# A change to a kernel

A Trainium2 kernel in raw Bass. Each change is traced through the code before it is run; then its result is given, and at the end why.

## The inputs

From the reference program:

~~~python
D_MODEL = 1024
BATCH = 1
SEQ = 256
DEPTH = 1
DEC_BATCH = 8
DEC_SEQ = 8
PAST_LEN = 2048
PAGE_SIZE = 128
SSD_D_INNER = D_MODEL
SSD_HEADDIM = 64
SSD_HEADS = SSD_D_INNER // SSD_HEADDIM
SSD_GROUPS = 2
SSD_STATE = 128
SSD_CONV = 4
SSD_CHUNK = 128
SSD_CONV_DIM = SSD_D_INNER + 2 * SSD_GROUPS * SSD_STATE
S5_WIDTH = D_MODEL
S5_GROUP = 16
S5_GROUPS = S5_WIDTH // S5_GROUP
S5_STATE = 64
IN_PROJ_SPLITS = (
    SSD_D_INNER,
    SSD_D_INNER + SSD_CONV_DIM,
    SSD_D_INNER + SSD_CONV_DIM + SSD_HEADS,
    SSD_D_INNER + SSD_CONV_DIM + SSD_HEADS + S5_WIDTH,
    SSD_D_INNER + SSD_CONV_DIM + SSD_HEADS + S5_WIDTH + D_MODEL,
)
IN_PROJ_DIM = SSD_D_INNER + SSD_CONV_DIM + SSD_HEADS + S5_WIDTH + 2 * D_MODEL
MEM_LEN = 256
MEM_HEADS = 4
MEM_HEAD_DIM = D_MODEL // MEM_HEADS
MOE_GROUPS = 4
MOE_EXPERTS_PER_GROUP = 8
MOE_TOP_K = 2
MOE_D_FF = D_MODEL // 2
NORM_EPS = 1e-6
kernel_name = 'hybrid_ssd_s5_memxattn_hmoe_step'
~~~

The reference program's inputs, by name, type and shape:

~~~text
x_prompt: float32 [1, 256, 1024]
x_sample: float32 [8, 8, 1024]
state_conv: float32 [1, 8, 3, 1536]
state_ssd: float32 [1, 8, 16, 64, 128]
state_s5_re: float32 [1, 8, 64, 64]
state_s5_im: float32 [1, 8, 64, 64]
cache_mem_k: float32 [1, 8, 256, 4, 256]
cache_mem_v: float32 [1, 8, 256, 4, 256]
mem_prompt: float32 [1, 256, 1024]
norm_mix_g: float32 [1, 1024]
w_in: float32 [1, 1024, 5648]
conv_w: float32 [1, 4, 1536]
conv_b: float32 [1, 1536]
ssd_dt_bias: float32 [1, 16]
ssd_a_log: float32 [1, 16]
ssd_d: float32 [1, 16]
ssd_norm_g: float32 [1, 1024]
w_ssd_branch: float32 [1, 1024, 1024]
s5_lambda_re: float32 [1, 64, 64]
s5_lambda_im: float32 [1, 64, 64]
s5_log_step: float32 [1, 64]
s5_b_re: float32 [1, 64, 64, 16]
s5_b_im: float32 [1, 64, 64, 16]
s5_c_re: float32 [1, 64, 16, 64]
s5_c_im: float32 [1, 64, 16, 64]
s5_d: float32 [1, 1024]
w_glu: float32 [1, 1024, 2048]
b_glu: float32 [1, 2048]
w_mix_out: float32 [1, 1024, 1024]
norm_mem_q_g: float32 [1, 1024]
norm_mem_kv_g: float32 [1, 1024]
w_mem_q: float32 [1, 1024, 1024]
w_mem_k: float32 [1, 1024, 1024]
w_mem_v: float32 [1, 1024, 1024]
w_mem_o: float32 [1, 1024, 1024]
norm_ffn_g: float32 [1, 1024]
w_router_group: float32 [1, 1024, 4]
b_router_group: float32 [1, 4]
w_router_expert: float32 [1, 1024, 32]
b_router_expert: float32 [1, 32]
w_exp_gate: float32 [1, 4, 8, 1024, 512]
w_exp_up: float32 [1, 4, 8, 1024, 512]
w_exp_down: float32 [1, 4, 8, 512, 1024]
norm_final_g: float32 [1024]
~~~

## The kernel

This version passes the check below. Parts that the changes do not touch are left out, as marked.

~~~python
from contextlib import ExitStack
import concourse.bass as bass
from concourse import mybir
F32 = mybir.dt.float32
F32R = mybir.dt.float32r
I32 = mybir.dt.int32
ACT = mybir.ActivationFunctionType
ALU = mybir.AluOpType
AX = mybir.AxisListType
P = 128
D = 1024
KT = D // P
NP, NS = 256, 64
T = NP + NS
NB, LS = 8, 8
ROWS = (128, 128, 64)
NC = 3
# ... lines 18 to 24 left out
NG, NE, TOPF = 4, 8, 512
EPS = 1e-6
TWO_PI = 6.283185307179586
PI = 3.1415925
BLK = 512
CH = 2048
RAW = 6
PAIR = 4
# ... lines 33 to 38 stand in the diff
COL = {"z": 0, "xbc": D, "dt": D + CD, "u5": D + CD + HEADS, "ga": D + CD + HEADS + D, "gb": D + CD + HEADS + 2 * D}
V_MIX, V_SSD, V_Q, V_KV, V_FFN, V_D5, V_GLU, V_CW, V_CB = 0, 8, 16, 24, 32, 40, 48, 64, 112
BLOCKS = (
    [(f"u5{i}", "w_in", COL["u5"] + BLK * i) for i in range(2)]
    + [(f"xbc{i}", "w_in", COL["xbc"] + BLK * i) for i in range(3)]
    + [(f"mk{i}", "w_mem_k", BLK * i) for i in range(2)]
    + [(f"mv{i}", "w_mem_v", BLK * i) for i in range(2)]
    + [(f"z{i}", "w_in", COL["z"] + BLK * i) for i in range(2)]
    + [(f"ga{i}", "w_in", COL["ga"] + BLK * i) for i in range(2)]
    + [(f"sb{i}", "w_ssd_branch", BLK * i) for i in range(2)]
    + [(f"gb{i}", "w_in", COL["gb"] + BLK * i) for i in range(2)]
    + [("gv0", "w_glu", 0), ("gg0", "w_glu", D), ("gv1", "w_glu", BLK), ("gg1", "w_glu", D + BLK)]
    + [(f"mx{i}", "w_mix_out", BLK * i) for i in range(2)]
    + [(f"q{i}", "w_mem_q", BLK * i) for i in range(2)]
    + [(f"o{i}", "w_mem_o", BLK * i) for i in range(2)]
)
BIDX = {b[0]: n for n, b in enumerate(BLOCKS)}
SPLIT0 = BIDX["z0"]
# ... lines 57 to 67 left out
def plan():
# ... lines 69 to 108 left out
    for b in range(NB):
# ... lines 110 to 113 left out
        j.append(f"sp{b}")
# ... lines 115 to 119 left out
PLAN = plan()
RB = 6
BANK = {job: (n % RB, n // RB) for n, job in enumerate(PLAN)}
assert len(BANK) == len(PLAN)
LAST = {f"{kind}{i}": f"{kind}{4 * i + 3}" for kind, n in (("u5", 2), ("xbc", 3), ("mk", 2)) for i in range(n)}
LAST.update({f"mv{i}": f"mv{2 * i + 1}" for i in range(2)})
SEMS = (
    "ld_par ld_x ld_mem ld_small ld_s5 ld_st0 ld_st1 ld_st2 ld_st3 ld_k0 ld_k1 ld_v0 ld_v1 ld_h ld_fin "
    "dve act pool consts rows ss var rs0 xn s5w s5c s5par bx cx inj "
# ... lines 129 to 135 stand in the diff
    ctx = ExitStack()
    with ctx:
        def sb(name, shape, dt=F32):
            return ctx.enter_context(nc.sbuf_tensor(name, shape, dt))
        def sem(name):
            return ctx.enter_context(nc.semaphore(name))
        ring_at = (nc.sbuf_base + 31) // 32 * 32
        ring = sb("ring", [P, RING * 4096])
        work_at = (nc.sbuf_base + 31) // 32 * 32
        work = sb("work", [P, 23820])
        def rounded(name, at, cols):
            return nc.alloc_sbuf_tensor_at(name, [P, cols], F32R, offset=at)
        usplit = rounded("usplit", ring_at + 4 * STAT_SLOTS * 4096, 4 * CH)
        ops = {at: rounded(f"ops{at}", work_at + 4 * at, KT * T) for at in (0, 2560, 9216, 13056, 15360, 15616, 18176)}
        wsplit = rounded("wsplit", ring_at, PAIR * 2 * CH)
        xsplit = rounded("xsplit", work_at + 4 * 9984, 2 * D)
        hsplit = rounded("hsplit", work_at + 4 * 14080, 4 * TOPF)
        slots = [ring[:, 4096 * i:4096 * (i + 1)] for i in range(RING)]
        def w(at, *dims):
            n = 1
            for d in dims:
                n *= d
            v = work[:, at:at + n]
            return view(v, dims)
        def r(at, *dims):
# ... lines 161 to 163 left out
            at += STAT_SLOTS * 4096
            return view(ring[:, at:at + n], dims)
# ... lines 166 to 174 left out
        before = sb("before", [P, P])
# ... lines 176 to 190 left out
        wr = sb("wr", [P, KT, NG + NG * NE])
        rbias = sb("rbias", [P, NG + NG * NE])
# ... lines 193 to 202 left out
        comb = sb("comb", [P, NC, NE])
        np_i = sb("np_i", [P, 1], I32)
        cg = sb("cg", [P, NG * NE])
        psum = [ctx.enter_context(nc.psum_tensor(f"bank{i}", [P, 512], F32)) for i in range(8)]
# ... lines 207 to 210 left out
        raw_in = [sem(f"raw_in{i}") for i in range(RAW)]
        def bank(job):
            return psum[BANK[job][0]]
        def got(eng, job):
            b, turn = BANK[job]
            eng.wait_ge(full[b], turn + 1)
        def done(eng, job):
            b, turn = BANK[job]
            eng.wait_ge(free[b], turn + 1)
# ... lines 220 to 224 left out
        def unit_of(name, half=0):
            return 2 * (BIDX[name] - SPLIT0) + half
        block = ctx.enter_context(nc.Block())
        xt = r(0, NC, D)
# ... lines 229 to 231 left out
        vm = w(7168, 2, D)
        xn = [w(5120, D), w(6144, D)]
        st_nat = w(7168, 2, 2, P)
        cv_nat = w(7680, CD)
        memraw = w(9216, 2, D)
        junk = w(11264, D)
# ... lines 238 to 267 left out
        kout = w(13056, 2, D)
        s5out = w(15104, 6, P)
        ncout = w(16128, CD)
        xdt = r(0, NC, D)
        wx = r(3072, NC, D)
# ... lines 273 to 275 left out
        s0T = r(11264, D)
        hl = r(8192, D)
# ... lines 278 to 295 left out
        h = w(20736, NC, D)
        uhi = [usplit[:, 2 * CH * i:2 * CH * i + CH].rearrange("p (k n) -> p k n", k=KT) for i in range(2)]
        ulo = [usplit[:, 2 * CH * i + CH:2 * CH * (i + 1)].rearrange("p (k n) -> p k n", k=KT) for i in range(2)]
        def op(at):
            return view(ops[at][:, :], (KT, T))
# ... lines 301 to 306 left out
        hn = w(17920, D)
        hn2T = w(0, KT, T)
        qT = w(2560, KT, T)
        kv = [w(9216, 2, 2, D), view(slots[5], (2, 2, D))]
        kbT = [w(13312, KT, MEM), w(5120, KT, MEM)]
        aoT = w(15360, KT, T)
        pr = [w(18944, MEM), w(17920, MEM)]
        pT = [w(19200, 2, P), w(18176, 2, P)]
        oS = w(19456, MEM)
        att = w(19712, 2, 4)
        tn = w(0, NC, D)
# ... lines 318 to 324 stand in the diff
        sil = [w(12032 + 512 * i, TOPF) for i in range(2)]
# ... lines 326 to 332 stand in the diff
        rt = w(18176, 24, NC, NE)
        rtl = w(18176 + 576, NC, NG + NG * NE)
        rte = w(18176 + 704, NC, NG * NE)
        gfin = w(0, D)
        fy = [w(1024 + 1024 * i, D) for i in range(2)]
        def wblock(name, c0):
            return a[name][0][:, c0:c0 + BLK].rearrange("(k p) n -> p k n", p=P)
        def blk(name):
            return slots[BIDX[name] % STAT_SLOTS].rearrange("p (k n) -> p k n", k=KT)
# ... lines 342 to 356 left out
        def _(sp):
            sp.dma_start(xt[:, 0:2, :], a["x_prompt"][0].rearrange("(c p) d -> p c d", p=P)).then_inc(s["ld_x"], 16)
            sp.dma_start(xt[0:NS, 2, :], a["x_sample"].rearrange("b l d -> (b l) d")).then_inc(s["ld_x"], 16)
            def load_block(n):
                name, weight, c0 = BLOCKS[n]
                m = n - STAT_SLOTS
                if m >= SPLIT0:
                    sp.wait_ge(s["wlo"], 2 * (m - SPLIT0) + 2)
                elif m >= 0:
# ... lines 366 to 375 stand in the diff
            for t in range(KT):
                if t == 2:
                    sp.wait_ge(s["out_s5"], 96)
                    sp.wait_ge(s["out_cv"], 32)
                if t >= 4:
                    sp.wait_ge(s[f"out_st{t % 4}"], 16 * (t // 4))
                sp.dma_start(hbuf[t % 4], a["state_ssd"][0].rearrange("b (t h) p n -> t (h p) b n", h=2)[t]).then_inc(
                    s[f"ld_st{t % 4}"], 16)
            for n in range(BIDX["ga1"], len(BLOCKS)):
                load_block(n)
                if BLOCKS[n][0] == "gb1":
                    sp.wait_ge(s["yn"], KT)
                    sp.dma_start(h[:, 0:2, :], a["x_prompt"][0].rearrange("(c p) d -> p c d", p=P)).then_inc(s["ld_h"], 16)
                    sp.dma_start(h[0:NS, 2, :], a["x_sample"].rearrange("b l d -> (b l) d")).then_inc(s["ld_h"], 16)
            sp.wait_ge(s["glu_used"], KT)
            sp.wait_ge(s["out_hl"], 16)
            for i in range(4):
                sp.wait_ge(s[f"out_st{i}"], 32)
            for b in range(NB):
                for i, (name, short) in enumerate((("cache_mem_k", "k"), ("cache_mem_v", "v"))):
                    if b >= 2:
                        if i == 0:
                            got(sp, f"kt{b - 2}3")
                        else:
# ... lines 400 to 424 stand in the diff
        def _(pool):
            n = [0]
            def q(ins):
                n[0] += 1
                ins.then_inc(s["pool"], 1)
                pool.wait_ge(s["pool"], n[0])
            def keep(v, pattern, base, cm, fill, op=ALU.is_ge):
                q(pool.affine_select(out=v, in_=v, compare_op=op, fill=fill, base=base, pattern=pattern,
# ... lines 433 to 438 left out
            q(pool.iota(iota[:, :], pattern=[[1, P]], base=0, channel_multiplier=0, allow_small_or_imprecise_dtypes=True))
# ... lines 440 to 456 left out
            def tables(oc):
# ... lines 458 to 465 left out
                for k in range(1, 6):
                    m = 2 ** k
                    new, old = tb[:, :, :, m:2 * m], tb[:, :, :, 0:m]
                    er = e[:, k, 0, js].unsqueeze(1).unsqueeze(3).to_broadcast([P, 2, 4, m])
                    ei = e[:, k, 1, js].unsqueeze(1).unsqueeze(3).to_broadcast([P, 2, 4, m])
                    pool.tensor_tensor(new, old, er, ALU.mult)
                    q(pool.tensor_tensor(tabtmp[:, :, :, 0:m], old, ei, ALU.mult))
                    pool.tensor_tensor(new[:, 0], new[:, 0], tabtmp[:, 1, :, 0:m], ALU.subtract)
                    q(pool.tensor_tensor(new[:, 1], new[:, 1], tabtmp[:, 0, :, 0:m], ALU.add))
                for ri in range(2):
                    ins = pool.tensor_copy(tb[:, ri, :, NP:T].rearrange("p j (b l) -> p j b l", b=NB),
                                           tb[:, ri, :, 0:LS].unsqueeze(2).to_broadcast([P, 4, NB, LS]))
# ... lines 478 to 480 left out
            for st in range(NST):
# ... lines 482 to 493 left out
                pool.tensor_tensor(sbuf[st % 3][:, 0], n1[:, 0], n2[:, 1], ALU.subtract)
# ... lines 495 to 504 left out
            for ri, part in enumerate(("re", "im")):
                pool.dma_start(o[part + "p"].rearrange("l b (s h) n -> (l b s) (h n)", h=2),
                               s5out[0:NST, ri]).then_inc(s["out_s5"], 16)
                for k in range(2):
                    pool.dma_start(o[part + "s"].rearrange("l b (s h) n -> (l b s) (h n)", h=2)[P * k:P * (k + 1)],
# ... lines 510 to 520 left out
            for c in range(NC):
                pool.wait_ge(s["fy"], c + 1)
                if c < 2:
                    pool.dma_start(o["yp"][0, P * c:P * (c + 1)], fy[c % 2]).then_inc(s[f"out_y{c}"], 16)
                else:
                    pool.dma_start(o["ys"].rearrange("b l d -> (b l) d"), fy[c % 2][0:NS]).then_inc(s["out_y2"], 16)
# ... lines 527 to 530 left out
        def _(act):
# ... lines 532 to 536 left out
            def rows(dst, src, sem_):
                act.dma_start(dst, src).then_inc(s[sem_], 16)
            for at, name in ((V_MIX, "norm_mix_g"), (V_SSD, "ssd_norm_g"), (V_Q, "norm_mem_q_g"), (V_KV, "norm_mem_kv_g"),
                             (V_FFN, "norm_ffn_g"), (V_D5, "s5_d"), (V_GLU, "b_glu")):
                k = a[name].shape[1] // P
                rows(vecrow[at:at + k], a[name][0].rearrange("(k p) -> k p", p=P), "ld_par")
            rows(vecrow[V_CW:V_CB], a["conv_w"][0].rearrange("t (k p) -> (t k) p", p=P), "ld_par")
            rows(vecrow[V_CB:124], a["conv_b"][0].rearrange("(k p) -> k p", p=P), "ld_par")
            rows(lamrow[0:NST, 0], a["s5_lambda_re"][0].rearrange("(s h) n -> s (h n)", h=2), "ld_par")
            rows(lamrow[0:NST, 1], a["s5_lambda_im"][0].rearrange("(s h) n -> s (h n)", h=2), "ld_par")
            rows(lsrow[0:NST], a["s5_log_step"][0].rearrange("(s h) -> s h", h=2), "ld_par")
            rows(dd8[0:KT], a["ssd_d"][0].rearrange("(s h) -> s h", h=2), "ld_par")
            for ri, name in enumerate(("s5_b_re", "s5_b_im")):
                rows(bnat[:, ri], a[name][0].rearrange("(s h) n k -> (h n) s k", h=2), "ld_s5")
            for ri, name in enumerate(("s5_c_re", "s5_c_im")):
                rows(cnat[:, ri], a[name][0].rearrange("(t i) k n -> (i k) t n", i=8), "ld_s5")
            for ri, name in enumerate(("state_s5_re", "state_s5_im")):
# ... lines 554 to 561 left out
            rows(rbias[:, NG:], a["b_router_expert"].to_broadcast([P, NG * NE]), "ld_small")
# ... lines 563 to 610 left out
            def conv_silu(m):
# ... lines 612 to 614 left out
                src = v[:, 256:344].rearrange("p (b l) -> p b l", b=NB)[:, :, 3:11]
                act.activation(xcT[:, m, NP:T].rearrange("p (b l) -> p b l", b=NB), src, ACT.Silu).then_inc(s["xc"], 1)
# ... lines 617 to 696 left out
            def split_unit(u):
                if u < UNITS:
# ... lines 699 to 702 left out
                    act.activation(uhi[u % 2], unit_raw(u), ACT.Copy).then_inc(s["whi"], 1)
# ... lines 704 to 722 left out
            for m in range(KT):
                if m % 2 == 0:
                    split_unit(unit_of("ga0") + m // 2 + 1)
# ... lines 726 to 803 left out
            exps(8, psum[6])
            for b in range(NB):
                if b < NB - 1:
                    keys(b + 1)
                got(act, f"sp{b}")
# ... lines 809 to 812 left out
                emptied(act.activation(pT[b % 2].rearrange("p m l -> p (m l)"), bank(f"sp{b}")[:, 0:256], ACT.Copy), f"sp{b}")
                if b < NB - 1:
                    exps(8 + b + 1, psum[6])
                if b == 1:
                    done(act, "ao13")
                    act.activation(ao_hi[:, :, 0:NP], aoT[:, :, 0:NP], ACT.Copy).then_inc(s["ao_hi"], 1)
            done(act, f"ot{NB - 1}")
            act.activation(ao_hi[:, :, NP:T], aoT[:, :, NP:T], ACT.Copy).then_inc(s["ao_hi"], 1)
            for i in range(1, 4):
                split_unit(unit_of("o0") + i + 1)
# ... lines 823 to 828 stand in the diff
            act.activation(rt[:, 12, :, 0:1], rt[:, 11, :, 0:1], ACT.Exp).then_inc(s["rt_e"], 1)
            npass = load_passes(act)
            with act.Fori(0, npass) as rr:
                for k in range(KT):
                    act.wait_ge(s["gx_full"], rr * 13 + k + 1)
                    act.activation(xg[:, :, k], psum[k % 4][:, :].rearrange("p (g l) -> p g l", g=NG), ACT.Copy,
                                   scale=vec[:, V_FFN + k:V_FFN + k + 1]).then_inc(s["gx_free"], 1)
                for g in range(NG):
                    act.wait_ge(s["gx_full"], rr * 13 + KT + g + 1)
# ... lines 838 to 867 stand in the diff
        @block.tensor
        def _(pe):
            at = [0]
            def take(job):
                assert PLAN[at[0]] == job, (PLAN[at[0]], job)
                at[0] += 1
                b, turn = BANK[job]
                if turn:
                    pe.wait_ge(free[b], turn)
                return psum[b]
# ... lines 878 to 881 left out
            def have(block_):
                k = BIDX[block_]
                pe.wait_ge(w_in_sem[k % STAT_SLOTS], 16 * (k // STAT_SLOTS + 1))
            def proj(kind, m, src, N):
# ... lines 886 to 890 left out
                for k in range(KT):
                    ins = nc.tensor.matmul(b[:, 0:N], wv[:, k, P * (m % 4):P * (m % 4 + 1)], src[:, k, 0:N],
                                           start=(k == 0), stop=(k == KT - 1))
                end(ins, job)
            def proj_tok(job, block_, src, c, R):
                b = take(job)
                wv = blk(block_)
                for k in range(KT):
                    ins = nc.tensor.matmul(b[0:R, :], src[:, k, P * c:P * c + R], wv[:, k, :],
# ... lines 900 to 903 left out
            pe.wait_ge(s["ld_par"], 16 * 13)
# ... lines 905 to 909 left out
            for i, (kind, c) in enumerate([("x", c) for c in range(NC)] + [("m", c) for c in range(2)]):
# ... lines 911 to 931 left out
            for t_, src in (("bt", bx), ("ct", cx)):
                pe.wait_ge(s["bx"] if t_ == "bt" else s["cx"], 1)
                for i in range(4):
                    b = take(f"{t_}{i}")
                    for k in range(2):
                        for ri in range(2):
                            ft = 2 * i + k
                            v = src[:, ri].rearrange("p a b c -> p (a b c)")[:, P * ft:P * (ft + 1)]
# ... lines 940 to 947 left out
            def s5_out(st):
                ft, i = st // 4, st % 4
                yb = psum[6 + ft % 2]
# ... lines 951 to 959 left out
            for st in range(NST):
                ft, i = st // 4, st % 4
                for ri, c in enumerate("ri"):
# ... lines 963 to 1115 left out
            def proj_split(kind, m, hi_, lo_):
# ... lines 1117 to 1120 left out
                pe.wait_ge(s["wlo"], u + 1)
# ... lines 1122 to 1127 left out
            def tok_split(kind, i, c, hi_, lo_):
                R, job, u = ROWS[c], f"{kind}{i}{c}", unit_of(f"{kind}0") + i
                b = take(job)
                pe.wait_ge(s["wlo"], u + 1)
# ... lines 1132 to 1161 left out
            def norm_tr(kind, use):
                for c in range(NC):
                    R = ROWS[c]
                    pe.wait_ge(s["hn2"], 3 * use + c + 1)
                    for hf in range(2):
                        b = take(f"{kind}{c}{hf}")
                        src = hn if kind == "hq" else tn[:, c]
                        for j in range(4):
                            ins = tr(b[:, P * j:P * j + R], src[0:R, P * (4 * hf + j):P * (4 * hf + j + 1)], R)
# ... lines 1171 to 1215 left out
            def sample_scores(bb):
# ... lines 1217 to 1221 left out
                for hd in range(MH):
                    for k in range(2):
                        ins = nc.tensor.matmul(psum[6][32 * hd:32 * hd + LS, 0:MEM], qT[:, 2 * hd + k, cols],
# ... lines 1225 to 1234 left out
            for bb in range(NB):
# ... lines 1236 to 1240 left out
                b = take(f"sp{bb}")
# ... lines 1242 to 1244 left out
                end(ins, f"sp{bb}")
                if bb < NB - 1:
                    sample_scores(bb + 1)
                done(pe, f"sp{bb}")
# ... lines 1249 to 1251 left out
                for hd in range(MH):
                    for k in range(2):
                        ins = nc.tensor.matmul(psum[7][32 * hd:32 * hd + LS, 0:MD], pT[bb % 2][:, k, 32 * hd:32 * hd + LS],
# ... lines 1255 to 1282 left out
            assert at[0] == len(PLAN)
            for i in range(RB):
                last = max(j for j in range(len(PLAN)) if j % RB == i)
                pe.wait_ge(free[i], last // RB + 1)
            npass = load_passes(pe)
            with pe.Fori(0, npass) as rr:
                pe.wait_ge(s["pg"], rr + 1)
                for k in range(KT):
                    if k < 4:
                        pe.wait_ge(s["sc_free"], rr * 6 + 1)
                    else:
                        pe.wait_ge(s["gx_free"], rr * 13 + k - 3)
                    for c in range(NC):
                        R = ROWS[c]
                        ins = nc.tensor.matmul(psum[k % 4][:, :], tn[0:R, c, P * k:P * (k + 1)], pg[0:R, c],
                                               start=(c == 0), stop=(c == NC - 1))
                    ins.then_inc(s["gx_full"], 1)
                for g in range(NG):
                    pe.wait_ge(s["gx_free"], rr * 13 + KT + g - 3)
                    for c in range(NC):
                        R = ROWS[c]
                        ins = tr(psum[(KT + g) % 4][:, P * c:P * c + R], pg[0:R, c, P * g:P * (g + 1)], R)
                    ins.then_inc(s["gx_full"], 1)
                pe.wait_ge(s["gx_free"], rr * 13 + 9)
                for g in range(NG):
                    for c in range(NC):
                        R = ROWS[c]
                        ins = nc.tensor.matmul(psum[0][:, NE * g:NE * (g + 1)], pg[0:R, c, P * g:P * (g + 1)], comb[0:R, c],
                                               start=(c == 0), stop=(c == NC - 1))
                ins.then_inc(s["gx_full"], 1)
# ... lines 1313 to 1319 stand in the diff
                        def split_product(bank_, hi_, lo_, wh, wl, start, stop):
                            nc.tensor.matmul(bank_, hi_, wh, start=start, stop=False)
                            nc.tensor.matmul(bank_, hi_, wl, start=False, stop=False)
                            return nc.tensor.matmul(bank_, lo_, wh, start=False, stop=stop)
                        def turn(x):
                            pe.wait_ge(s["hh"], e2 + x + 3)
                            pe.wait_ge(s["hthi"], e2 + x + 1)
                            pe.wait_ge(s["htlo"], e2 + x + 1)
                            for j in range(4):
                                ins = tr(psum[4][:, P * j:P * (j + 1)], hh[x][:, P * j:P * (j + 1)])
                            ins.then_inc(s["t_full"], 1)
                        for pos, (x, part, half) in enumerate(CHUNKS):
                            pe.wait_ge(s["lo"], b2 + pos + 1 + LO0)
                            k_ = 4 if part < 2 else 2
                            wh, wl = (v[pos % PAIR].rearrange("p (k n) -> p k n", k=k_) for v in (whi, wlo))
                            if part < 2:
                                if part == 0 and half == 0:
                                    pe.wait_ge(s["hh"], e2 + x + 1)
                                for k in range(4):
                                    kk = 4 * half + k
                                    ins = split_product(psum[2 * part + x][:, :], xhi[:, kk], xlo[:, kk], wh[:, k], wl[:, k],
                                                        kk == 0, kk == KT - 1)
                            else:
# ... lines 1343 to 1349 stand in the diff
                                        ins = split_product(psum[6 + n_][:, :], hthi[x][:, jj], htlo[x][:, jj],
                                                            wh[:, j, BLK * n_:BLK * (n_ + 1)], wl[:, j, BLK * n_:BLK * (n_ + 1)],
                                                            two == 0 and x == 0 and jj == 0,
                                                            two == NE // 2 - 1 and x == 1 and jj == 3)
                            ins.then_inc(s["chunk_done"], 1)
                            if pos == 5:
# ... lines 1356 to 1362 stand in the diff
                        if k >= 2:
# ... lines 1364 to 1370 stand in the diff
        def _(dve):
            n = [0]
            def q(ins):
                n[0] += 1
                ins.then_inc(s["dve"], 1)
                dve.wait_ge(s["dve"], n[0])
            TT, TS, STT = dve.tensor_tensor, dve.tensor_scalar, dve.scalar_tensor_tensor
            def root(use, k=5):
                TS(var[:, 0:k], ss[:, 0:k], 1.0 / D, EPS, ALU.mult, ALU.add).then_inc(s["var"], 1)
# ... lines 1380 to 1386 left out
            dve.wait_ge(s["ld_par"], 16 * 13)
# ... lines 1388 to 1390 left out
            dve.tensor_copy(lamrow[0:NST, 2].rearrange("p (h n) -> p h n", h=2), lsrow[0:NST].unsqueeze(2).to_broadcast([NST, 2, 64]))
            dve.tensor_copy(ddrow[0:KT].rearrange("p (h n) -> p h n", h=2),
                            dd8[0:KT].unsqueeze(2).to_broadcast([KT, 2, 64])).then_inc(s["rows"], 1)
# ... lines 1394 to 1400 left out
            for i, (kind, c) in enumerate([("x", c) for c in range(NC)] + [("m", c) for c in range(2)]):
                R = ROWS[c] if kind == "x" else P
                src = xt[0:R, c] if kind == "x" else memraw[:, c]
# ... lines 1404 to 1406 left out
                TS(xn[i % 2][0:R], src, rs[0:R, i:i + 1], None, ALU.mult).then_inc(s["xn"], 1)
                dst, v0 = (hnT, V_MIX) if kind == "x" else (mnT, V_KV)
                for hf in range(2):
                    job = f"{kind}{c}{hf}"
                    got(dve, job)
                    emptied(TT(dst[:, 4 * hf:4 * hf + 4, P * c:P * c + R],
                               bank(job)[:, :].rearrange("p (k l) -> p k l", k=4)[:, :, 0:R],
                               vec[:, v0 + 4 * hf:v0 + 4 * hf + 4].unsqueeze(2).to_broadcast([P, 4, R]), ALU.mult), job)
# ... lines 1415 to 1421 left out
            q(TS(k_, k_, magic, None, ALU.subtract))
# ... lines 1423 to 1433 left out
            for k in range(1, 8):
                q(TT(t1, e[:, k - 1, 0], e[:, k - 1, 0], ALU.mult))
                q(TT(t2, e[:, k - 1, 1], e[:, k - 1, 1], ALU.mult))
                q(TT(e[:, k, 0], t1, t2, ALU.subtract))
# ... lines 1438 to 1447 left out
            q(TS(t0, lbr, 1.0, None, ALU.subtract))
# ... lines 1449 to 1454 left out
            q(TT(t1, t1, t2, ALU.subtract))
            q(TT(ci, t1, den, ALU.mult))
            dve.wait_ge(s["ld_s5"], 16 * 7)
            crb, cib = (v.unsqueeze(2).to_broadcast([P, NST, S5K]) for v in (cr, ci))
            tm = view(tmp512, (NST, S5K))
            tm2 = view(junk[:, 0:512], (NST, S5K))
            for ri in range(2):
                q(TT(tm, bnat[:, ri], crb, ALU.mult))
                q(TT(tm2, bnat[:, 1 - ri], cib, ALU.mult))
                q(TT(tm, tm, tm2, ALU.subtract if ri == 0 else ALU.add))
# ... lines 1465 to 1475 left out
            lb = [v.unsqueeze(1).to_broadcast([P, NB, NST]) for v in (lbr, lbi)]
            tj = view(tmp512[:, 0:256], (NB, NST))
            for ri in range(2):
                q(TT(inj[:, ri], h0s[:, ri], lb[0], ALU.mult))
                q(TT(tj, h0s[:, 1 - ri], lb[1], ALU.mult))
                ins = TT(inj[:, ri], inj[:, ri], tj, ALU.subtract if ri == 0 else ALU.add)
# ... lines 1482 to 1500 left out
            def y5_read(ft):
                dve.wait_ge(s["y5_full"], 4 * ft + 4)
                STT(out=u5T[:, ft], in0=u5T[:, ft], scalar=vec[:, V_D5 + ft:V_D5 + ft + 1], in1=psum[6 + ft % 2][:, 0:T],
                    op0=ALU.mult, op1=ALU.add).then_inc(s["y5_free"], 1)
            def double_tables(oc):
# ... lines 1506 to 1509 left out
                for k in (6, 7):
                    m = 2 ** k
                    new, old = tb[:, :, :, m:2 * m], tb[:, :, :, 0:m]
                    er = e[:, k, 0, js].unsqueeze(1).unsqueeze(3).to_broadcast([P, 2, 4, m])
                    ei = e[:, k, 1, js].unsqueeze(1).unsqueeze(3).to_broadcast([P, 2, 4, m])
                    TT(new, old, er, ALU.mult)
                    q(TT(tabtmp2[:, :, :, 0:m], old, ei, ALU.mult))
                    TT(new[:, 0], new[:, 0], tabtmp2[:, 1, :, 0:m], ALU.subtract)
# ... lines 1518 to 1525 left out
            for st in range(NST):
# ... lines 1527 to 1566 left out
                if st == 29:
# ... lines 1568 to 1573 left out
                    TT(dtl, tot, csk, ALU.subtract).then_inc(s["cs_in"], 1)
# ... lines 1575 to 1579 left out
            for c in range(NC):
                R = ROWS[c]
                for i in range(2):
                    job = f"tr{c}{i}"
                    got(dve, job)
                    src = bank(job)[0:R, :].rearrange("p (n d) -> p n d", n=8)
# ... lines 1586 to 1601 left out
            def gaps(i):
                for c in range(NC):
# ... lines 1604 to 1611 left out
                    TT(d_, d_, mask.unsqueeze(1).to_broadcast([R, 4, R]), ALU.add).then_inc(s["csd"], 1)
            gaps(0)
            for i in range(4):
                g = i // 2
                for c in range(NC):
                    R, d_ = ROWS[c], dm[i % 2][c][0:ROWS[c]]
                    dve.wait_ge(s["csm"], 3 * i + c + 1)
                    TT(d_, d_, cbT[0:R, c, g, 0:R].unsqueeze(1).to_broadcast([R, 4, R]), ALU.mult).then_inc(s["mt"], 1)
# ... lines 1620 to 1639 left out
            for g in range(2):
                cols = slice(512 * g, 512 * g + 512)
                q(TT(hl[:, cols].rearrange("p (n d) -> p n d", n=8), s0T[:, cols].rearrange("p (n d) -> p n d", n=8),
                     etot[:, 1, 8 * g:8 * g + 8].unsqueeze(2).to_broadcast([P, 8, HD]), ALU.mult))
                got(dve, f"s1{g}")
                emptied(TT(hl[:, cols], hl[:, cols], bank(f"s1{g}")[:, :], ALU.add), f"s1{g}")
            def split_unit(u):
                if u < UNITS:
                    dve.wait_ge(s["whi"], u + 1)
                    TT(ulo[u % 2], unit_raw(u), uhi[u % 2].bitcast(F32), ALU.subtract).then_inc(s["wlo"], 1)
            def low(part, high, whole, v, count):
                dve.wait_ge(s[part + "_hi"], count)
                TT(v(high[1]), v(whole), v(high[0]).bitcast(F32), ALU.subtract).then_inc(s[part + "_lo"], 1)
# ... lines 1653 to 1660 left out
            emptied(TS(yv, bank("ssy")[:, 0:T], 1.0 / D, EPS, ALU.mult, ALU.add), "ssy")
# ... lines 1662 to 1669 left out
            split_unit(unit_of("ga0", 1))
            for m in range(KT):
                low("yb", (yb_hi, yb_lo), y, lambda x: x[:, m], m + 1)
            for i in range(1, 4):
                split_unit(unit_of("ga0") + i + 1)
# ... lines 1675 to 1709 left out
            def norm(kind, use, gain, dst):
                dve.wait_ge(s["ss"], 5 + 3 * use)
                root(use, 3)
                for c in range(NC):
# ... lines 1714 to 1717 left out
                    for hf in range(2):
                        job = f"{kind}{c}{hf}"
                        got(dve, job)
                        emptied(TT(dst[:, 4 * hf:4 * hf + 4, P * c:P * c + R],
                                   bank(job)[:, :].rearrange("p (k l) -> p k l", k=4)[:, :, 0:R],
                                   vec[:, gain + 4 * hf:gain + 4 * hf + 4].unsqueeze(2).to_broadcast([P, 4, R]), ALU.mult), job)
# ... lines 1724 to 1730 left out
            def minus_max(k, src):
                q(dve.reduce_max(att[:, k % 2, 3:4], src[:, 0:MEM], AX.X))
# ... lines 1733 to 1742 left out
            dve.memset(psum[6][:, :], 0.0)
            dve.memset(psum[7][:, :], 0.0).then_inc(s["zeroed"], 1)
# ... lines 1745 to 1772 left out
            minus_max(8, psum[6])
            for b in range(NB):
# ... lines 1775 to 1779 left out
                if b < NB - 1:
                    dve.wait_ge(s["sb_full"], b + 2)
                    minus_max(8 + b + 1, psum[6])
                dve.wait_ge(s["ob_full"], b + 1)
                TS(oS, psum[7][:, 0:MD], inv, None, ALU.mult).then_inc(s["osb"], 1)
# ... lines 1785 to 1788 left out
            for i in range(4):
                if i:
                    split_unit(unit_of("o0") + i + 1)
                for c in range(NC):
                    R, job = ROWS[c], f"o{i}{c}"
                    got(dve, job)
                    v = h[0:R, c, 256 * i:256 * (i + 1)]
# ... lines 1796 to 1801 stand in the diff
            emptied(TT(rtl[0:NS, 2], bank("lg")[0:NS, 72:108], rbias[0:NS, :], ALU.add), "lg")
            done(dve, "lg")
            def top(i):
                return rt[:, i, :, 0:1]
            def wide(v, k):
                return v.to_broadcast([P, NC, k])
            def first_max(src, k, mx, out):
                q(dve.tensor_reduce(top(mx), src, AX.X, ALU.max))
                q(TT(rt[:, 3, :, 0:k], src, wide(top(mx), k), ALU.is_equal))
                q(STT(out=rt[:, 5, :, 0:k], in0=rt[:, 3, :, 0:k], scalar=-99.0,
                      in1=iota[:, 0:k].unsqueeze(1).to_broadcast([P, NC, k]), op0=ALU.mult, op1=ALU.add))
# ... lines 1813 to 1818 left out
            TT(rt[:, 1, :, 0:NG], lgG, wide(top(0), NG), ALU.subtract).then_inc(s["rt_a"], 1)
            q(TT(rte.rearrange("p c (g e) -> p c g e", g=NG), lgE.rearrange("p c (g e) -> p c g e", g=NG),
                 oh.unsqueeze(3).to_broadcast([P, NC, NG, NE]), ALU.mult))
            q(dve.tensor_reduce(rt[:, 8], rte.rearrange("p c (g e) -> p c e g", g=NG), AX.X, ALU.add))
            q(first_max(rt[:, 8], NE, 9, 10))
            q(STT(out=rt[:, 13], in0=rt[:, 10], scalar=-1e30, in1=rt[:, 8], op0=ALU.mult, op1=ALU.add))
            q(first_max(rt[:, 13], NE, 14, 15))
            TT(top(11), top(14), top(9), ALU.subtract).then_inc(s["rt_a"], 1)
# ... lines 1827 to 1829 left out
            dve.wait_ge(s["rt_e"], 2)
            q(TS(top(16), top(12), 1.0, None, ALU.add))
            q(dve.reciprocal(top(16), top(16)))
            q(TT(top(16), top(16), top(7), ALU.mult))
            q(TT(top(17), top(16), top(12), ALU.mult))
# ... lines 1835 to 1840 stand in the diff
            STT(out=rg[0:NS, 2, :], in0=bank("rk")[0:NS, 8:12], scalar=1.0, in1=oh[0:NS, 2], op0=ALU.add, op1=ALU.mult)
            emptied(dve.reduce_max(rt[:, 19, 0, 0:1], bank("rk")[:, 16:16 + NG], AX.X), "rk")
            done(dve, "rk")
            q(TS(rg[:, :, :], rg[:, :, :], 1.0, None, ALU.subtract))
# ... lines 1845 to 1863 stand in the diff
                            dve.wait_ge(s["chunk_done"], b2 + (4, 8)[x] + CD0)
                            dve.wait_ge(s["sil"], e2 + x + 1)
                            STT(out=hh[x], in0=sil[x], scalar=cg[:, bass.ds(g * NE + 2 * two + x, 1)], in1=psum[2 + x][:, :],
                                op0=ALU.mult, op1=ALU.mult).then_inc(s["hh"], 1)
                        def ht(x):
                            dve.wait_ge(s["hthi"], e2 + x + 2)
# ... lines 1870 to 1895 stand in the diff
                        dve.wait_ge(s["sc_full"], rr * 6 + k + 1)
                        v = h[0:R, c, BLK * i:BLK * (i + 1)]
                        TT(v, v, psum[k % 2][0:R, :], ALU.add).then_inc(s["sc_free"], 1)
                TS(rg[:, :, :], rg[:, :, :], float(P), None, ALU.subtract).then_inc(s["rgdec"], 1)
                dve.wait_ge(s["rgdec"], rr + 1)
            q(TS(rs1[:, 0:1], rs[:, 0:1], 1.0, None, ALU.mult))
            TS(rs1[:, 0:1], rs[:, 0:1], 1.0, None, ALU.mult).then_inc(s["fin"], 1)
# ... lines 1903 to 1905 left out
            for c in range(NC):
# ... lines 1907 to 1909 left out
                q(TS(fy[c % 2][0:R], h[0:R, c], rs[0:R, c:c + 1], None, ALU.mult))
                TT(fy[c % 2][0:R], fy[c % 2][0:R], gfin[0:R], ALU.mult).then_inc(s["fy"], 1)
_INS = [
# ... lines 1913 to 1916 left out
    'norm_ffn_g', 'w_router_group', 'b_router_group', 'w_router_expert', 'b_router_expert', 'w_exp_gate', 'w_exp_up',
    'w_exp_down', 'norm_final_g',
]
_OUTS = [
    ("yp", (1, NP, D)), ("ys", (NB, LS, D)), ("cvp", (1, 1, 3, CD)), ("ssdp", (1, 1, HEADS, HD, STATE)),
# ... lines 1922 to 1940 left out
~~~

## The check

Each version is built for the chip and then run in the instruction-level simulator with its race detector on. The run must end, and the outputs must be finite and agree with the reference within bounds. A version can fail by a data race, a semaphore race, a deadlock, NaN or inf, wrong values, a read of memory that it has not written, or a refusal by the build. The simulator fills memory that was never written with NaN and refuses most reads of bytes that still belong to an earlier tile.

## Change 1, to the kernel above

~~~diff
--- before.py
+++ after.py
@@ -33,6 +33,7 @@
 CHUNKS = [(x, part, half) for x, part in ((0, 0), (0, 1), (1, 0), (1, 1), (0, 2), (1, 2)) for half in range(2)]
 NCH = len(CHUNKS)
 GCH = NCH * NE // 2
+AHEAD = PAIR
 CD0, LO0 = 8, RAW
 RING = 6
 STAT_SLOTS = 3
@@ -129,7 +130,7 @@
     "tab_half tab_ready tab_used scan s5rot sl y5_full y5_free convout xc "
     "dtx sp_e dt_ready cs_in wdec etot bblk csd csm mt y_done ysq yr yn glu_used "
     "whi wlo hn_hi hn_lo yb_hi yb_lo u5_hi u5_lo mrg_hi mrg_lo q_hi q_lo ao_hi ao_lo hn2 nmax pexp sb_full ob_full osb zeroed rt_a rt_e rt_oh npass "
-    "fin_y pg gx_full gx_free xhi xlo chunk_done hi lo sil hh t_full hthi htlo y_free sc_full sc_free rgdec fin fy "
+    "pg gx_full gx_free xhi xlo chunk_done hi lo sil hh t_full hthi htlo y_free sc_full sc_free rgdec fin fy "
     "out_v out_k out_s5 out_cv out_st0 out_st1 out_st2 out_st3 out_hl out_y0 out_y1 out_y2"
 ).split()
 def layer(nc, a, o):
@@ -318,7 +319,7 @@
         tT = w(11008, KT, T)
         pg = w(3072, NC, NG * P)
         xg = w(4608, NG, KT, P)
-        yall = w(3584, NG + 1, D)
+        yall = w(4608, NG, D)
         pgT = w(8704, NG, T)
         tT = w(11008, KT, T)
         xhi, xlo = (view(xsplit[:, D * i:D * (i + 1)], (KT, P)) for i in range(2))
@@ -326,7 +327,7 @@
         hh = [w(13056 + 512 * i, TOPF) for i in range(2)]
         hthi, htlo = ([view(hsplit[:, TOPF * (2 * j + i):TOPF * (2 * j + i + 1)], (4, P)) for i in range(2)]
                       for j in range(2))
-        raw = [ring[:, PAIR * 2 * CH + CH * i:PAIR * 2 * CH + CH * (i + 1)] for i in range(4)]
+        raw = [ring[:, at:at + CH] for at in (20480, 22528, 16384, 18432)]
         raw += [w(16128 + CH * i, CH) for i in range(2)]
         whi = [wsplit[:, 2 * CH * i:2 * CH * i + CH] for i in range(PAIR)]
         wlo = [wsplit[:, 2 * CH * i + CH:2 * CH * (i + 1)] for i in range(PAIR)]
@@ -366,10 +367,10 @@
                     got(sp, LAST[BLOCKS[m][0]])
                 sp.dma_start(slots[n % STAT_SLOTS].rearrange("p (k n) -> p k n", k=KT), wblock(weight, c0)).then_inc(
                     w_in_sem[n % STAT_SLOTS], 16)
-            for n in range(2):
-                load_block(n)
+            sp.wait_ge(s["ld_par"], 16 * 13)
+            load_block(0)
             sp.dma_start(memraw, a["mem_prompt"][0].rearrange("(c p) d -> p c d", p=P)).then_inc(s["ld_mem"], 16)
-            for n in range(2, BIDX["ga0"] + 1):
+            for n in range(1, BIDX["ga0"] + 1):
                 load_block(n)
             sp.wait_ge(s["y5_full"], NST)
             done(sp, "s5o1")
@@ -400,25 +401,32 @@
                             sp.wait_ge(s["ob_full"], b - 1)
                     sp.dma_start(kv[b % 2][:, i], a[name][0, b].rearrange("(c p) h d -> p c (h d)", p=P)).then_inc(
                         s[f"ld_{short}{b % 2}"], 16)
-            got(sp, f"o3{NC - 1}")
             sp.wait_ge(s["ob_full"], NB)
-            for name, v in (("chunk_done", CD0), ("lo", LO0), ("hh", 2), ("hthi", 1), ("htlo", 1), ("y_free", 1), ("xlo", 1),
-                            ("sc_free", 1)):
+            for name, v in (("chunk_done", CD0), ("lo", LO0), ("hh", 2), ("hthi", 1), ("htlo", 1), ("y_free", 1),
+                            ("sc_free", 1), ("xlo", 1)):
                 sp.sem_inc(s[name], v)
+            def load_chunk(g, skip, two, pos):
+                x, part, half = CHUNKS[pos]
+                slot, ex = pos % RAW, 2 * two + x
+                if part < 2:
+                    src = a[("w_exp_gate", "w_exp_up")[part]][0, skip:][bass.ds(g, 1), ex, 512 * half:512 * (half + 1)]
+                else:
+                    src = a["w_exp_down"][0, skip:][bass.ds(g, 1), ex, 256 * half:256 * (half + 1)]
+                sp.dma_start(raw[slot].rearrange("p (k n) -> p k n", k=4 if part < 2 else 2),
+                             src.rearrange("g (k p) f -> p (g k) f", p=P)).then_inc(raw_in[slot], 16)
+            def load_group(rr, g, after, skip):
+                for m in range(AHEAD, AHEAD + GCH):
+                    sp.wait_ge(s["lo"], (rr * NG + g) * GCH + m + 1)
+                    load_chunk(g if m < GCH else after, 0 if m < GCH else skip, m % GCH // NCH, m % NCH)
+            for pos in range(AHEAD):
+                if pos == 2:
+                    got(sp, f"o3{NC - 1}")
+                load_chunk(0, 0, 0, pos)
             npass = load_passes(sp)
             with sp.Fori(0, npass) as rr:
-                with sp.Fori(0, NG) as g:
-                    for two in range(NE // 2):
-                        for pos, (x, part, half) in enumerate(CHUNKS):
-                            n = (rr * NG + g) * GCH + two * NCH + pos
-                            slot, ex = pos % RAW, 2 * two + x
-                            sp.wait_ge(s["lo"], n + 1)
-                            if part < 2:
-                                src = a[("w_exp_gate", "w_exp_up")[part]][0, bass.ds(g, 1), ex, 512 * half:512 * (half + 1)]
-                            else:
-                                src = a["w_exp_down"][0, bass.ds(g, 1), ex, 256 * half:256 * (half + 1)]
-                            sp.dma_start(raw[slot].rearrange("p (k n) -> p k n", k=4 if part < 2 else 2),
-                                         src.rearrange("g (k p) f -> p (g k) f", p=P)).then_inc(raw_in[slot], 16)
+                with sp.Fori(0, NG - 1) as g:
+                    load_group(rr, g, g, 1)
+                load_group(rr, NG - 1, 0, 0)
             sp.wait_ge(s["fin"], 1)
             sp.dma_start(gfin, a["norm_final_g"].rearrange("(a d) -> a d", a=1).to_broadcast([P, D])).then_inc(s["ld_fin"], 16)
         @block.gpsimd
@@ -823,6 +831,11 @@
             done(act, f"o3{NC - 1}")
             squares(act, 8)
             root(2, 3)
+            def chunk_hi(pos, turn):
+                act.wait_ge(raw_in[pos % RAW], turn)
+                act.activation(whi[pos % PAIR], raw[pos % RAW], ACT.Copy).then_inc(s["hi"], 1)
+            for pos in range(AHEAD):
+                chunk_hi(pos, 16)
             act.wait_ge(s["rt_a"], 1)
             act.activation(rt[:, 2, :, 0:NG], rt[:, 1, :, 0:NG], ACT.Exp).then_inc(s["rt_e"], 1)
             act.wait_ge(s["rt_a"], 2)
@@ -838,30 +851,37 @@
                     act.activation(pgT[:, g], psum[(KT + g) % 4][:, 0:T], ACT.Copy).then_inc(s["gx_free"], 1)
                 act.wait_ge(s["gx_full"], rr * 13 + 13)
                 act.activation(cg[:, :], psum[0][:, 0:NG * NE], ACT.Copy).then_inc(s["gx_free"], 1)
-                with act.Fori(0, NG) as g:
-                    base = (rr * NG + g) * GCH
-                    act.wait_ge(s["chunk_done"], base - 4 + CD0)
-                    act.wait_ge(s["xlo"], rr * NG + g + 1)
+                def tokens(g):
                     act.activation(xhi, xg[:, bass.ds(g, 1)].rearrange("p g k l -> p (g k) l"), ACT.Copy).then_inc(s["xhi"], 1)
+                def group(g, last):
+                    grp = rr * NG + g
+                    base = grp * GCH
                     for two in range(NE // 2):
                         b2 = base + two * NCH
                         def silu(x):
                             act.wait_ge(s["chunk_done"], b2 + (2, 6)[x] + CD0)
                             act.activation(sil[x], psum[x][:, :], ACT.Silu).then_inc(s["sil"], 1)
                         def ht(x):
-                            act.wait_ge(s["t_full"], (rr * NG + g) * NE + 2 * two + x + 1)
+                            act.wait_ge(s["t_full"], grp * NE + 2 * two + x + 1)
                             act.activation(hthi[x].rearrange("p j n -> p (j n)"), psum[4][:, :], ACT.Copy).then_inc(s["hthi"], 1)
                         for pos in range(NCH):
-                            act.wait_ge(raw_in[pos % RAW], ((rr * NG + g) * (GCH // RAW) + two * (NCH // RAW) + pos // RAW + 1) * 16)
-                            act.wait_ge(s["chunk_done"], b2 + pos - PAIR + 1 + CD0)
-                            act.activation(whi[pos % PAIR], raw[pos % RAW], ACT.Copy).then_inc(s["hi"], 1)
+                            act.wait_ge(s["chunk_done"], b2 + pos + 1 + CD0)
+                            m = pos + AHEAD
+                            chunk_hi(m, (grp * (GCH // RAW) + two * (NCH // RAW) + m // RAW + 1) * 16)
+                            if pos == 1:
+                                silu(0)
                             if pos == 5:
-                                silu(0)
-                            if pos == 9:
                                 silu(1)
                                 ht(0)
-                            if pos == 11:
+                            if pos == 7:
+                                if two == NE // 2 - 1 and not last:
+                                    tokens(g + 1)
                                 ht(1)
+                act.wait_ge(s["chunk_done"], rr * (NG * GCH) + CD0)
+                tokens(0)
+                with act.Fori(0, NG - 1) as g:
+                    group(g, False)
+                group(NG - 1, True)
             act.wait_ge(s["fin"], 1)
             squares(act, 11)
             root(3, 3)
@@ -1313,7 +1333,6 @@
                 with pe.Fori(0, NG) as g:
                     grp = rr * NG + g
                     base = grp * GCH
-                    pe.wait_ge(s["gx_free"], rr * 13 + 13)
                     pe.wait_ge(s["xlo"], grp + 2)
                     for two in range(NE // 2):
                         b2, e2 = base + two * NCH, grp * NE + 2 * two
@@ -1343,7 +1362,7 @@
                                 if half == 0:
                                     pe.wait_ge(s["htlo"], e2 + x + 2)
                                     if two == 0 and x == 0:
-                                        pe.wait_ge(s["y_free"], grp + 2)
+                                        pe.wait_ge(s["y_free"], grp + 1)
                                 for j in range(2):
                                     jj = 2 * half + j
                                     for n_ in range(2):
@@ -1356,7 +1375,7 @@
                                 turn(0)
                             if pos == 8:
                                 turn(1)
-                pe.wait_ge(s["fin_y"], rr + 1)
+                pe.wait_ge(s["y_free"], rr * NG + NG + 1)
                 for i in range(2):
                     for c in range(NC):
                         R, k = ROWS[c], 3 * i + c
@@ -1364,7 +1383,7 @@
                             pe.wait_ge(s["sc_free"], rr * 6 + k)
                         for g in range(NG):
                             ins = nc.tensor.matmul(psum[k % 2][0:R, :], pgT[:, g, P * c:P * c + R],
-                                                   yall[:, g + 1, BLK * i:BLK * (i + 1)], start=(g == 0), stop=(g == NG - 1))
+                                                   yall[:, g, BLK * i:BLK * (i + 1)], start=(g == 0), stop=(g == NG - 1))
                         ins.then_inc(s["sc_full"], 1)
                 pe.wait_ge(s["sc_free"], rr * 6 + 7)
         @block.vector
@@ -1796,6 +1815,11 @@
                     emptied(TT(v, v, bank(job)[0:R, 0:256], ALU.add), job)
             norm("ft", 2, V_FFN, tT)
             q(dve.memset(rtl, 0.0))
+            def chunk_lo(pos, n):
+                dve.wait_ge(s["hi"], n)
+                TT(wlo[pos % PAIR], raw[pos % RAW], whi[pos % PAIR].bitcast(F32), ALU.subtract).then_inc(s["lo"], 1)
+            chunk_lo(0, 1)
+            chunk_lo(1, 2)
             got(dve, "lg")
             TT(rtl[:, 0:2], bank("lg")[:, 0:72].rearrange("p (c n) -> p c n", c=2),
                rbias[:, :].unsqueeze(1).to_broadcast([P, 2, 36]), ALU.add)
@@ -1835,6 +1859,7 @@
             q(TT(comb[:, :, :], rt[:, 10], wide(top(16), NE), ALU.mult))
             q(TT(rt[:, 18], rt[:, 15], wide(top(17), NE), ALU.mult))
             q(TT(comb[:, :, :], comb[:, :, :], rt[:, 18], ALU.add))
+            chunk_lo(2, 3)
             got(dve, "rk")
             STT(out=rg[:, 0:2, :], in0=bank("rk")[:, 0:8].rearrange("p (c g) -> p c g", c=2), scalar=1.0, in1=oh[:, 0:2],
                 op0=ALU.add, op1=ALU.mult)
@@ -1845,19 +1870,20 @@
             q(TS(rt[:, 20, 0, 0:1], rt[:, 19, 0, 0:1], float(P), 1.0, ALU.is_gt, ALU.add))
             q(TS(rt[:, 21, 0, 0:1], rt[:, 19, 0, 0:1], float(2 * P), None, ALU.is_gt))
             TT(np_i[:, :], rt[:, 20, 0, 0:1], rt[:, 21, 0, 0:1], ALU.add).then_inc(s["npass"], 1)
+            chunk_lo(3, 4)
             npass = load_passes(dve)
             with dve.Fori(0, npass) as rr:
                 for c in range(NC):
                     for g in range(NG):
                         ins = TS(pg[:, c, P * g:P * (g + 1)], iota[:, :], rg[:, c, g:g + 1], None, ALU.is_equal)
                 ins.then_inc(s["pg"], 1)
-                with dve.Fori(0, NG) as g:
+                def tokens(g, n):
+                    dve.wait_ge(s["xhi"], n)
+                    TT(xlo, xg[:, bass.ds(g, 1)].rearrange("p g k l -> p (g k) l"), xhi.bitcast(F32), ALU.subtract).then_inc(
+                        s["xlo"], 1)
+                def group(g, last):
                     grp = rr * NG + g
                     base = grp * GCH
-                    dve.wait_ge(s["gx_free"], rr * 13 + 13)
-                    dve.wait_ge(s["xhi"], grp + 1)
-                    TT(xlo, xg[:, bass.ds(g, 1)].rearrange("p g k l -> p (g k) l"), xhi.bitcast(F32), ALU.subtract).then_inc(
-                        s["xlo"], 1)
                     for two in range(NE // 2):
                         b2, e2 = base + two * NCH, grp * NE + 2 * two
                         def hidden(x):
@@ -1870,26 +1896,25 @@
                             TT(htlo[x].rearrange("p j n -> p (j n)"), psum[4][:, :],
                                hthi[x].rearrange("p j n -> p (j n)").bitcast(F32), ALU.subtract).then_inc(s["htlo"], 1)
                         for pos in range(NCH):
+                            if pos == 3:
+                                hidden(0)
                             if pos == 7:
-                                hidden(0)
-                            if pos == 11:
                                 hidden(1)
-                            dve.wait_ge(s["hi"], b2 + pos + 1)
-                            TT(wlo[pos % PAIR], raw[pos % RAW], whi[pos % PAIR].bitcast(F32), ALU.subtract).then_inc(s["lo"], 1)
-                            if two == 0 and pos == 3:
-                                dve.wait_ge(s["chunk_done"], base + CD0)
-                                for i in range(2):
-                                    ins = dve.tensor_copy(yall[:, bass.ds(g, 1), BLK * i:BLK * (i + 1)],
-                                                          psum[6 + i][:, :].unsqueeze(1))
-                                ins.then_inc(s["y_free"], 1)
-                            if pos == 9:
+                            chunk_lo(pos + AHEAD, b2 + pos + AHEAD + 1)
+                            if pos == 5:
                                 ht(0)
-                            if pos == 11:
+                            if pos == 7:
+                                if two == NE // 2 - 1 and not last:
+                                    tokens(g + 1, grp + 2)
                                 ht(1)
-                dve.wait_ge(s["chunk_done"], rr * (NG * GCH) + (NG * GCH + CD0))
-                for i in range(2):
-                    ins = dve.tensor_copy(yall[:, NG, BLK * i:BLK * (i + 1)], psum[6 + i][:, :])
-                ins.then_inc(s["fin_y"], 1)
+                    dve.wait_ge(s["chunk_done"], base + GCH + CD0)
+                    for i in range(2):
+                        ins = dve.tensor_copy(yall[:, bass.ds(g, 1), BLK * i:BLK * (i + 1)], psum[6 + i][:, :].unsqueeze(1))
+                    ins.then_inc(s["y_free"], 1)
+                tokens(0, rr * NG + 1)
+                with dve.Fori(0, NG - 1) as g:
+                    group(g, False)
+                group(NG - 1, True)
                 for i in range(2):
                     for c in range(NC):
                         R, k = ROWS[c], 3 * i + c
~~~

### Trace

1. Hunks in order.
- `AHEAD = PAIR` is 4. `fin_y` leaves SEMS.
- `yall` becomes `w(4608, NG, D)`. `raw[0..3]` become ring words 20480, 22528, 16384, 18432.
- SP start: a wait on `ld_par`, then the mem load moves after block 0.
- SP tail: initial increments come before `got(o32)`. Four chunks are preloaded and the loop runs four chunks ahead, with the last group peeled.
- ACT: `chunk_hi` for 0..3 before routing; `group`, `tokens`, and moved `silu`/`ht`.
- PE: the `gx_free` wait is removed, `y_free` goes to `grp + 1`, `fin_y` is replaced, `yall` index is g.
- DVE: `chunk_lo` 0..3 during routing, `tokens`, and the yall copy moved to the group end.

2. SP start. The ACT `rows` on `ld_par` number 7 + 2 + 2 + 1 + 1 = 13, so 16*13 is reachable. The printed rows wait on nothing from SP; lines 532 to 536 are left out. Mem still loads before block 3, the first that waits on PE.

3. Preload targets. Is anything live there? Slot 5 is words 20480..24575, which is `kv[1]`, and raw 0 and 1 lie in it. `sp.wait_ge(s["ob_full"], NB)` stands before, and PE raises it after the last V product. Raw 2 and 3 are 16384..20479, the upper half of `usplit` (12288..20479), so `uhi[1]`, `ulo[1]`. `got(sp, "o32")` at pos 2 puts them after the last projection. An earlier `out_hl` wait covers `hl`.

4. `whi[0..3]` and `wlo[0..3]` cover ring 0..16383: the stationary slots and the usplit lower half. ACT writes after `done(act, "o32")`, DVE after `hi`. PE's weight reads all precede that. Closed. Raw 4 and 5 are work 16128..20223, over `rt`. Their first load sits inside the loop after `load_passes(sp)`. The `npass` increment comes on the last TT that reads `rt`; the body of `load_passes` is left out, but the call keeps its place.

5. Initial counts. `lo` gets 6 from SP before the first load, and DVE's increments depend on those loads, so they follow it. SP at m=4 waits for 5, m=5 for 6, m=6 for 7 (chunk 0 split). In general chunk n waits n+1 = 6 + (n-6) + 1, the release of its slot. First m=4, a middle m=27, last m=51 all obey this. Chunks 48..51 of a group use slots 0..3, since 48 % 6 = 0.

6. Addresses. `[0, 1:][ds(g,1)]` with g 0..2 names groups 1..3 for m ≥ 48. In-group m uses skip 0. The peeled call reads group 3, then group 0 for the next pass. After the last pass four extra chunks are loaded, split and never used; ACT and DVE consume them, so nothing is left pending.

7. `raw_in` turn: preload 16. In loop (grp*8 + two*2 + m//6 + 1)*16; m=4 gives 16 on slot 4, m=6 gives 32 on slot 0, m=15 gives 48 on slot 3. Chunk 15 is that slot's third load, so 48 is right. A slot has one DMA in flight.

8. `whi` reuse. ACT waits `chunk_done >= b2+pos+1+8`, so chunk pos is done before `whi[pos % 4]` takes pos+4. DVE waits `hi >= b2+pos+5`, four preloads plus pos+1, right. `wlo` is guarded by the same chain.

9. Deadlock by hand, one `two`. PE runs 0..3 from preloads. ACT 0: hi(4); ACT 1: hi(5), silu(0) needs 2 done. DVE 0..2: lo(4), lo(5), lo(6). DVE 3: hidden(0) needs chunks 0..3 and sil, then lo(7). PE 4, 5, then turn(0) needs hh from hidden(0), given. ACT 5: hi(9), silu(1), ht(0) on that turn. DVE 5: lo(9), ht(0). PE 6, 7, 8 need lo(8) and htlo, given; turn(1) needs hidden(1). DVE 7 runs hidden(1) after chunks 0..7 and sil(1), before lo(11). ACT 7: hi(11), ht(1) awaits turn(1), which needs nothing later from ACT. PE 9..11 use lo(9..11) and ht(1). No cycle. At a group end DVE waits chunk 47 after lo(51) is issued, whose hi(51) needs chunk 47 and the load of chunk 51, and no later chunk of PE.

10. Tokens. ACT overwrites `xhi` at two=3, pos 7, after chunk 7 is done. CHUNKS 0..7 are PE's only readers of xhi/xlo. DVE waits `xhi >= grp+2`: one from tokens(0), one per later group, right, then writes `xlo`. PE waits `xlo >= grp+2` with SP's 1 counted. For a new pass, ACT waits `rr*192 + 8`, all previous chunks done.

11. `yall` against `xg`: both are 4608..8703, 1024 words per group. Does the copy of group g destroy unread tokens? It writes xg[g] only; ACT read it in tokens(g), which DVE awaited through `xhi`, and DVE read it itself. Tokens(g+1) reads the next 1024 words. Next pass ACT rewrites xg after `gx_full`, which PE issues after its scatter products. `pg` ends at 4608, `pgT` begins at 8704.

12. Removed `gx_free >= rr*13+13` on PE and DVE: it guarded psum 0..3, `cg`, `pgT` and xg. ACT now issues tokens(0) after all those copies, and `xhi` to `xlo` reaches PE and DVE. The Trainium skill's PSUM page calls ScalarE's queue strict FIFO and says increments attached to an engine instruction fire on completion, so xhi stands behind the cg copy. ACT's own read of xg is covered too: it waits `gx_full` 13, behind PE's wait for `gx_free` 9, after the eight xg copies.

13. `y_free`: SP 1, then 1 per group. PE group 0 waits 1, group 1 waits 2 (after copy 0), and the scatter waits rr*4+5, after copy 3. So banks 6 and 7 are not written during the copy: until chunk 8, PE works in banks 0..4. The PSUM page's bank collision rule is respected. Every yall slice is written before the scatter reads it.

14. Other banks. Bank 0 for the next `two` waits `hh >= e2+x+1`, which follows sil; banks 2 and 3 are freed by the same hh. Bank 4 is read by ACT, then by DVE after `hthi`; turn waits for both. `sil`, `hh`, `hthi` reuse is held by the same chains.

15. Added DVE splits between router steps touch ring buffers only and do not disturb `q` counts. Operands are SBUF tiles starting at partition 0, the same kinds as before. `bass.ds(3, 1)` with a plain integer and `bass.ds(g + 1, 1)` stay in bounds.

16. Weighing: no fault was found. The riskiest access is the yall copy over xg, closed by tokens(g) having finished, with `dve.wait_ge(s["chunk_done"], base + GCH + CD0)` ahead of the copy. Next is the dropped `gx_free` wait, closed by ACT order behind `xhi`. What remains is left-out lines and the detector's view of ACT order. A pass is forecast.

Verdict before the run: it passes the check (chance of passing: 84 in 100).

### Result

The version passed the check.

## Why change 1 passed

A near version deadlocked:

~~~text
DeadlockException: Deadlock detected!
simulate(): machine quiescent with 31 timeline(s) still parked — deadlock:
  core 0 I-10030: parked on SemWait { wait: SyncWait { sync_type: semaphore, id: 191, ant_name: Some("hthi"), wait_mode: sem_ge_reg, wait_value: None, wait_reg: Some("DVE_tmp_10027") }, receive_overhead_ns: 7 }
  core 0 I-1396: parked on SemWait { wait: SyncWait { sync_type: semaphore, id: 198, ant_name: Some("fy"), wait_mode: sem_ge_imm, wait_value: Some(1), wait_reg: None }, receive_overhead_ns: 8 }
[cut]
~~~

From that version to this one (the hunks that bear on the fault; one other is left out):

~~~diff
--- before.py
+++ after.py
@@ -1363,5 +1363,5 @@
                                     pe.wait_ge(s["htlo"], e2 + x + 2)
                                     if two == 0 and x == 0:
-                                        pe.wait_ge(s["y_free"], grp + 2)
+                                        pe.wait_ge(s["y_free"], grp + 1)
                                 for j in range(2):
                                     jj = 2 * half + j
~~~

The easiest place to break is the accumulator handshake on `y_free`. The yall copy now closes each group, after `dve.wait_ge(s["chunk_done"], base + GCH + CD0)`, so before the down product of group number `grp`, counted over all passes, only SP's initial 1 and `grp` copies have arrived. `pe.wait_ge(s["y_free"], grp + 1)` matches this: group 0 asks 1, group 1 asks 2, and the scatter asks `rr * NG + NG + 1`, 5 in the first pass.

The near version asked `grp + 2`. In group 0 PE needs 2 at pos 8 while `y_free` is 1. The copy that would raise it waits for all 48 chunks, so the cycle closes. PE never reaches `turn(1)`, which follows pos 8. ACT's `ht(1)` gets no `t_full`, and DVE's `ht(1)` needs `hthi` 3 when it holds 2 (SP's 1 and `ht(0)`). That fits the message's parked wait on `hthi` with a `DVE_tmp` register; the `fy` wait is likely gpsimd waiting for the final output. The rule comes from the code's counts and the message. The other differing hunk is not printed; the changed `y_free` wait closes the cycle by itself.

The copy may overwrite `xg[g]` because DVE waited for `xhi`, which covers ACT's read, and its own read in `tokens(g)` is covered by `dve.wait_ge(s["chunk_done"], base + GCH + CD0)`, since PE's chunks stand behind its wait on `xlo`.

The trace in hindsight. Step 13 decided it: recounted, `y_free` is 1 before group 0, 2 after the first copy and 5 before the first scatter, each equal to its wait. Step 9 follows the turns and hidden products correctly but leaves `y_free` out; step 13 supplies it. Steps 7, 8, 10 and 11 recount correctly. Steps 3 and 4 lean partly on left-out lines: PE's increment of `ob_full`, and `load_passes`. The result settles for the simulator step 15's `bass.ds(g + 1, 1)` and step 16's doubt about the detector's view of ACT order. Chip behaviour is not run.

To carry over. When a release moves from the start of the next loop trip to the end of the current one, recount the semaphore at the consumer's first wait, initial increments included, and check that the releasing engine does not itself wait for work of that consumer that stands behind the wait needing this release.
